# A change to a kernel

A Trainium2 kernel in raw Bass. Each change is traced through the code before it is run; then its result is given, and at the end why.

## The inputs

From the reference program:

~~~python
D_MODEL = 1024
BATCH = 1
SEQ = 1024
DEPTH = 2
DEC_BATCH = 8
DEC_SEQ = 8
PAST_LEN = 8192
PAGE_SIZE = 128
N_MIXERS = 2
N_ATT_LAYERS = (DEPTH + 1) // 2
N_DN_LAYERS = DEPTH // 2
EPS = 1e-6
N_HEADS = 8
HEAD_DIM = D_MODEL // N_HEADS
N_KV_HEADS = 2
GROUP = N_HEADS // N_KV_HEADS
ATT_WIDTH = N_HEADS * HEAD_DIM
IDX_HEADS = 8
IDX_DIM = 64
TOPK_MAX = 256
Q_BLOCK = 128
ATT_SIZES = (ATT_WIDTH, N_KV_HEADS * HEAD_DIM, N_KV_HEADS * HEAD_DIM, IDX_HEADS * IDX_DIM, IDX_DIM, IDX_HEADS, ATT_WIDTH)
ATT_IN = 2 * ATT_WIDTH + 2 * N_KV_HEADS * HEAD_DIM + IDX_HEADS * IDX_DIM + IDX_DIM + IDX_HEADS
DN_HEADS = 8
DN_DK = 128
DN_DV = 128
DN_WIDTH = DN_HEADS * DN_DV
CONV_W = 4
CONV_DIM = 2 * DN_HEADS * DN_DK + DN_WIDTH
CHUNK = 64
DN_IN = CONV_DIM + DN_WIDTH + 2 * DN_HEADS
kernel_name = 'dsa_gated_deltanet_hybrid_step'
_drawn_inputs = setup_inputs
def setup_inputs(seed: int = 0) -> dict:
    key = jax.random.key(seed)
    ks = jax.random.split(key, 24)
    n_pages = PAST_LEN // PAGE_SIZE
    n_pool = (5 * DEC_BATCH * n_pages) // 4
    def nrm(k, shape, scale=1.0):
        return scale * jax.random.normal(k, shape, jnp.float32)
    page_table = jax.random.permutation(ks[7], n_pool)[: DEC_BATCH * n_pages].reshape(DEC_BATCH, n_pages).astype(jnp.int32)
    dt = jnp.exp(jax.random.uniform(ks[20], (N_DN_LAYERS, DN_HEADS), jnp.float32, np.log(1e-3), np.log(1e-1)))
    return {
        'x_prompt': nrm(ks[0], (BATCH, SEQ, D_MODEL)),
        'x_sample': nrm(ks[1], (DEC_BATCH, DEC_SEQ, D_MODEL)),
        'cache_k': nrm(ks[2], (n_pool, PAGE_SIZE, N_ATT_LAYERS, N_KV_HEADS, HEAD_DIM)),
        'cache_v': nrm(ks[3], (n_pool, PAGE_SIZE, N_ATT_LAYERS, N_KV_HEADS, HEAD_DIM)),
        'cache_idx_k': nrm(ks[4], (n_pool, PAGE_SIZE, N_ATT_LAYERS, IDX_DIM)),
        'state_dn_S': nrm(ks[5], (DEC_BATCH, N_DN_LAYERS, DN_HEADS, DN_DK, DN_DV), 0.1),
        'state_dn_conv': nrm(ks[6], (DEC_BATCH, N_DN_LAYERS, CONV_W - 1, CONV_DIM)),
        'page_table': page_table,
        'att_norm': 1.0 + nrm(ks[8], (N_ATT_LAYERS, D_MODEL), 0.05),
        'att_w_in': nrm(ks[9], (N_ATT_LAYERS, D_MODEL, ATT_IN), D_MODEL ** -0.5),
        'att_q_gain': 1.0 + nrm(ks[10], (N_ATT_LAYERS, HEAD_DIM), 0.05),
        'att_k_gain': 1.0 + nrm(ks[11], (N_ATT_LAYERS, HEAD_DIM), 0.05),
        'att_ik_gain': 1.0 + nrm(ks[12], (N_ATT_LAYERS, IDX_DIM), 0.05),
        'att_w_out': nrm(ks[13], (N_ATT_LAYERS, ATT_WIDTH, D_MODEL), ATT_WIDTH ** -0.5),
        'dn_norm': 1.0 + nrm(ks[14], (N_DN_LAYERS, D_MODEL), 0.05),
        'dn_w_in': nrm(ks[15], (N_DN_LAYERS, D_MODEL, DN_IN), D_MODEL ** -0.5),
        'dn_conv_w': nrm(ks[16], (N_DN_LAYERS, CONV_W, CONV_DIM), CONV_W ** -0.5),
        'dn_A_log': jnp.log(jax.random.uniform(ks[17], (N_DN_LAYERS, DN_HEADS), jnp.float32, 1.0, 16.0)),
        'dn_dt_bias': dt + jnp.log(-jnp.expm1(-dt)),
        'dn_o_gain': 1.0 + nrm(ks[18], (N_DN_LAYERS, DN_DV), 0.05),
        'dn_w_out': nrm(ks[19], (N_DN_LAYERS, DN_WIDTH, D_MODEL), DN_WIDTH ** -0.5),
    }
def setup_inputs(seed=0):
    import zlib
    import numpy as np
    out = dict(_drawn_inputs(seed))
    spreads = {}
    factors = {'att_q_gain': 8.0}
    for name, (base, spread) in spreads.items():
        noise = np.random.default_rng([zlib.crc32(name.encode()), seed]).standard_normal(out[name].shape)
        drawn = base * np.exp(spread * noise) if base else spread * noise
        out[name] = __import__('jax').numpy.asarray(drawn.astype(out[name].dtype))
    for name, factor in factors.items():
        out[name] = (out[name] * factor).astype(out[name].dtype)
    return out
~~~

## The kernel

This version passes the check below. Parts that the changes do not touch are left out, as marked.

~~~python
from contextlib import ExitStack
import numpy as np
import concourse.bass as bass
from concourse import mybir
F32 = mybir.dt.float32
I32 = mybir.dt.int32
U32 = mybir.dt.uint32
ALU = mybir.AluOpType
ACT = mybir.ActivationFunctionType
AX = mybir.AxisListType
P = 128
DM = 1024
KT = DM // P
SEQ = 1024
NT = SEQ // P + 1
ROWS = NT * P
DB, DS = 8, 8
# ... lines 18 to 22 left out
H, G, HD = 8, 2, 128
# ... lines 24 to 38 left out
TOPK_IN = {"index": (0, 4), "index_late": (4, 15), "sample_scores": (15, 44), "heads": (34 + 32, len(SEARCH))}
# ... lines 40 to 73 left out
def prompt_topk(keep, junk, dve, link):
# ... lines 75 to 113 left out
    def run(first, last):
        for group, k in SEARCH[first:last]:
# ... lines 116 to 170 left out
        def sb(name, shape, dt=F32):
            return ctx.enter_context(nc.sbuf_tensor(name, shape, dt))
# ... lines 173 to 509 left out
def gather_keys(pool, d, keep, k_in, first, last):
    rows = d["cache_idx_k"].rearrange("n (j r) l e -> (n j) (r l e)", r=KEYS)
    for n in range(first, last):
# ... lines 513 to 523 left out
        def sb(name, shape, dt=F32):
            return ctx.enter_context(nc.sbuf_tensor(name, shape, dt))
# ... lines 526 to 655 left out
def head_project(nc, env, between):
# ... lines 657 to 659 left out
    with ExitStack() as ctx:
        def sb(name, shape, dt=F32):
            return ctx.enter_context(nc.sbuf_tensor(name, shape, dt))
# ... lines 663 to 930 left out
        def _(dve):
            toplink = env["topk_chain"]["link"]
            topk, first = prompt_topk(keep, junk, dve, toplink), TOPK_IN["heads"][0]
# ... lines 934 to 961 left out
            for n in range(5, m):
                topk(first + n - 5, first + n - 4)
# ... lines 964 to 977 left out
def extraction(env, sem):
# ... lines 979 to 981 left out
    def run(dve, first, last):
        link = state.setdefault("link", chain(dve, sem))
        for n in range(first, last):
# ... lines 985 to 1001 left out
        def sb(name, shape, dt=F32):
            return ctx.enter_context(nc.sbuf_tensor(name, shape, dt))
# ... lines 1004 to 1304 left out
        def sb(name, shape, dt=F32):
            return ctx.enter_context(nc.sbuf_tensor(name, shape, dt))
# ... lines 1307 to 1514 left out
def conv_attend(nc, env, between):
# ... lines 1516 to 1550 left out
    with ExitStack() as ctx:
        def sb(name, shape, dt=F32):
            return ctx.enter_context(nc.sbuf_tensor(name, shape, dt))
# ... lines 1554 to 1704 left out
        def _(pe):
# ... lines 1706 to 1807 left out
            def product(i, r, dst, left, right, first, last):
                for k in range(4):
                    ins = pe.matmul(dst, left[:, k, :], right[:, k, :], start=(first and k == 0), stop=(last and k == 3), skip_group_check=True)
# ... lines 1811 to 2155 left out
def dn_sample(nc, env):
# ... lines 2157 to 2164 left out
    with ExitStack() as ctx:
        def sb(name, shape, dt=F32):
            return ctx.enter_context(nc.sbuf_tensor(name, shape, dt))
# ... lines 2168 to 2237 left out
        def _(pool):
# ... lines 2239 to 2253 left out
            for b in range(DB):
                t = slice(b * DS, (b + 1) * DS)
                for w, first in ((0, H), (1, 0)):
                    link(pool.tensor_copy(spread[:, :, b, w, t], y[:, first:first + H, t]))
# ... lines 2258 to 2409 left out
def dn_scan(nc, env):
    d, keep = env["dram"], env["keep"]
    ident, beta, g = keep["ident"], keep["beta"], keep["g"]
    HG = H // 2
    BS = 16
    with ExitStack() as ctx:
        def sb(name, shape, dt=F32):
            return ctx.enter_context(nc.sbuf_tensor(name, shape, dt))
        def sem(name):
            return new_sem(nc, env, "sc_" + name)
        wo = keep["home"][:].rearrange("p (h n) -> p h n", h=H)
        S = sb("S_p", [P, H, HD])
        Ss = [keep["w_out_s"][:].rearrange("p a (b v) -> p (a b) v", v=HD), keep["S_s"][:]]
        qkv, gz, y = ([keep[f"{k}{i}"] for i in range(2)] for k in ("qkv_t", "gz_t", "y_t"))
        sq = keep["home"][:].rearrange("p (h b m) -> p h b m", h=H, b=DB)
        tri, blk, m1c, m2c, lev, bsel, i16, b16 = (keep[k] for k in FRONT)
        gsel = sb("gsel", [P, DB, H])
        eglS = sb("eglS", [P, DB, H])
        dec = sb("decay", [P, H, P])
        qk = sb("qk_decay", [P, 2, H, P])
        A = dec
        L = sb("L", [P, 2, H, P])
        T = sb("T", [P, H, P])
        flat = T[:].rearrange("p h c -> p (h c)")
        T32, TT32 = (flat[:, 256 * a:256 * a + 256].rearrange("p (h c) -> p h c", c=32) for a in range(2))
        T64 = flat[0:64, 512:].rearrange("p (h c) -> p h c", c=64)
        LN = H * NB
        Bb = sb("blk_in", [LN, 17 * BS])
        Xb = sb("blk_inv", [LN, 17 * BS])
        XbT = sb("blk_inv_t", [LN, BS, BS])
        prod = sb("blk_prod", [LN, 512])
        Mb = sb("blk_mid", [LN, 64])
        pk = sb("blk_packed", [P, 2, H, BS])
        TT = sb("TT", [P, 2, H, P])
        Y = sb("Y", [P, H, P])
        flat = Y[:].rearrange("p h c -> p (h c)")
        Y16, Y32 = (flat[:, 256 * a:256 * a + 256].rearrange("p (h c) -> p h c", c=32) for a in range(2))
        Y64 = flat[0:64, 512:].rearrange("p (h c) -> p h c", c=64)
        bv = sb("beta_v", [P, 2, H, P])
        kd = sb("k_decay", [P, 2, H, P])
        gcl = sb("gcl", [P, 2, NT, H])
        ngc = sb("ngc", [P, NT, H])
        ex = sb("exps", [P, 3, NT, H])
        nbe = sb("nbe", [P, 2, H])
        rhs = sb("rhs", [P, H, HD])
        qs = sb("qS_s", [P, H, HD])
        u = sb("u", [P, H, HD])
        o = sb("o_t", [P, H, HD])
        sqo = rhs
        sso = sb("ss_o", [P, H])
        rso = sb("rs_o", [P, H])
        mhalf = sb("mhalf_o", [P, H])
        ogT = sb("ogT_dn", [P, H, P])
        mgc = sb("minus_gc", [P, NT, H])
        ssk = sb("ss_qk", [P, 2, 2 * H])
        rqk = sb("r_qk", [P, 2, 2 * H])
        br = sb("beta_r", [P, 2, H])
        brr = sb("beta_rr", [P, 2, H])
        rq = sb("r_q", [P, 2, H])
        rqq = sb("r_qq", [P, 2, H])
        kdm = [sb("k_masked", [P, H, P]), Y]
        PA = ctx.enter_context(nc.psum_tensor("PA", [P, 4, 512], F32))
        PB = ctx.enter_context(nc.psum_tensor("PB", [P, 3, 512], F32))
        PY = ctx.enter_context(nc.psum_tensor("PY", [P, 512], F32))
        wo_in, qs_ok, half_ok = sem("wo_in"), sem("qs_ok"), sem("half_ok")
        front_in, q1_in, gy1_in, ss_in = (env["stores"][k] for k in ("front_in", "q1_in", "gy1_in", "ss_in"))
        in_ = [sem("in0"), sem("in1")]
        gz_in, y_in = [sem("gz_in0"), sem("gz_in1")], [sem("y_in0"), sem("y_in1")]
        fa, fb = sem("PA_filled"), sem("PB_filled")
        a_dve, a_act = sem("PA_read_dve"), sem("PA_read_act")
        b_dve, b_act = sem("PB_read_dve"), sem("PB_read_act")
        fy, y_dve = sem("PY_filled"), sem("PY_read")
        gvec_ok, ex_ok, ed_ok, L_ok, T1_ok = (sem(s) for s in ("gvec_ok", "ex_ok", "ed_ok", "L_ok", "T1_ok"))
        rn_ok, kd_ok, kraw_ok, sqk_ok = sem("rn_ok"), sem("kd_ok"), sem("kraw_ok"), sem("sqk_ok")
        dec_ok, eq_ok, rk_ok = sem("dec_ok"), sem("eq_ok"), sem("rk_ok")
        blk_out, blk_in, inv_ok, TT_ok, T_ok, diag_ok = (sem(s) for s in ("blk_out", "blk_in", "inv_ok", "TT_ok", "T_ok", "diag_ok"))
        inv_out, pk_in = [sem("inv_out0"), sem("inv_out1")], [sem("pk_in0"), sem("pk_in1")]
        sq_ok, ssr_ok, rso_ok, og_ok, kdm_ok, gsel_ok, s_zero = (
            sem(s) for s in ("sq_ok", "ssr_ok", "rso_ok", "og_ok", "kdm_ok", "gsel_ok", "s_zero"))
        st = [env["stores"][f"y2_out{u}"] for u in range(2)]
        s_out = env["stores"]["s_out"]
        dch, pch = sem("dve_chain"), sem("pool_chain")
        STEPS = (1, 2)
        EARLY = 6
        def lnum(n, l):
            return l if n == 0 else n + 2
        def strip(b):
            return slice(32 * b, 32 * b + 32)
        def inverse_done(n, r):
            return ra.turn[("dTT", 0, STEPS[-1], r) if n == 0 else ("dTT", n, 6)]
        ua, ub = [], []
        for n in range(NT):
            if n == 0:
                ua += [((what, n, r), a_dve) for what in ("kt", "qt") for r in range(2)]
                ua += [(("gc", n), a_dve), (("gs", n), a_act)]
            ua += [((what, n, r), a_dve) for what in ("R", "kk", "qk") for r in range(2)]
            ua += [(("vt", n, r), a_act) for r in range(2)]
            if n >= 2:
                ua += [(("qt", n, r), a_dve) for r in range(2)]
            if n == 0:
                ua += [(("L1", n, r), a_dve) for r in range(2)]
                ua += [((what, 1, r), a_dve) for what in ("kt", "qt") for r in range(2)]
            if n == 0:
                for l in STEPS:
                    ua += [(("Y", n, l, r), a_act) for r in range(2)]
                    for r in range(2):
                        ua.append((("dTT", n, l, r), a_dve))
                        if l < STEPS[-1]:
                            ua.append((("dT", n, l, r), a_dve))
            else:
                for l in (4, 5):
                    ua += [(("Y", n, l), a_act), (("dTT", n, l), a_dve), (("dT", n, l), a_dve)]
                if n + 1 < NT:
                    ua.append((("kt", n + 1, 0), a_dve))
                ua += [(("Y", n, 6), a_act)]
                if n + 1 < NT:
                    ua.append((("kt", n + 1, 1), a_dve))
                ua += [(("dTT", n, 6), a_dve)]
            if n == 0:
# ... lines 2529 to 2554 left out
        def in_turn(norm_in, prep, values, first, level, write, base, read_state, read_more, solve, tail, output):
# ... lines 2556 to 2558 left out
            first(0)
# ... lines 2560 to 2562 left out
            for n in range(NT):
                more = n + 1 < NT
                if more:
# ... lines 2566 to 2568 left out
                if more:
# ... lines 2570 to 2572 left out
                if more:
# ... lines 2574 to 2576 left out
                tail(n, more)
# ... lines 2578 to 2581 left out
        def write_blocks(eng, n, first, last):
            for b in range(first, last):
# ... lines 2584 to 2637 left out
        def _(pe):
# ... lines 2639 to 2688 left out
            def first(n):
# ... lines 2690 to 2695 left out
            def level(n, l):
                p = n % 2
                for r in range(2):
                    ra.claim(pe, ("Y", n, l, r))
                    pe.wait_ge(L_ok, lnum(n, l) + 1)
                    pe.wait_ge(a_dve, ra.turn["L1", n, r] if l == 1 else ra.turn["dTT", n, l - 1, r])
                    for h in range(HG):
                        hh = HG * r + h
                        ins = pe.matmul(a4(("Y", n, l, r))[:, h, :], L[:, lnum(n, l) % 2, hh, :], TT[:, p, hh, :], start=True, stop=True)
                    ins.then_inc(fa, 1)
                for r in range(2):
                    pe.wait_ge(a_act, ra.turn["Y", n, l, r])
# ... lines 2708 to 2712 left out
                    for h in range(HG):
                        hh = HG * r + h
                        ins = pe.matmul(a4(("dTT", n, l, r))[:, h, :], T[:, hh, :], Y[:, hh, :], start=True, stop=True)
                    ins.then_inc(fa, 1)
                    if l < STEPS[-1]:
                        ra.claim(pe, ("dT", n, l, r))
                        for h in range(HG):
                            hh = HG * r + h
                            ins = pe.matmul(a4(("dT", n, l, r))[:, h, :], Y[:, hh, :], T[:, hh, :], start=True, stop=True)
                        ins.then_inc(fa, 1)
            def middle16(n):
                ra.claim(pe, ("Y", n, 4))
                pe.wait_ge(L_ok, lnum(n, 4) + 1)
                pe.wait_ge(TT_ok, n)
                out = packed(("Y", n, 4), 32)
# ... lines 2728 to 2731 left out
            def join16(n):
                pe.wait_ge(a_act, ra.turn["Y", n, 4])
# ... lines 2734 to 2746 left out
            def middle32(n):
                ra.claim(pe, ("Y", n, 5))
                pe.wait_ge(a_dve, ra.turn["dTT", n, 4])
                out = packed(("Y", n, 5), 32)
# ... lines 2751 to 2754 left out
            def join32(n):
                pe.wait_ge(a_act, ra.turn["Y", n, 5])
# ... lines 2757 to 2768 left out
            def middle64(n):
                ra.claim(pe, ("Y", n, 6))
                pe.wait_ge(diag_ok, 2 * n - 1)
                pe.wait_ge(a_dve, ra.turn["dTT", n, 5])
                out = packed(("Y", n, 6), 64)
# ... lines 2774 to 2776 left out
            def join64(n):
                pe.wait_ge(a_act, ra.turn["Y", n, 6])
                pe.wait_ge(a_dve, ra.turn["dT", n, 5])
                ra.claim(pe, ("dTT", n, 6))
                out = packed(("dTT", n, 6), 64)
                for hh in range(H):
                    ins = pe.matmul(out[0:64, hh, :], T64[:, hh, :], Y64[:, hh, :], start=True, stop=True)
                ins.then_inc(fa, 1)
            def read_state(n):
                p = n % 2
                if n == 0:
                    pe.wait_ge(ss_in, 32)
                    for r in range(2):
                        rb.claim(pe, ("XS", n, r))
                        for h in range(HG):
                            hh = HG * r + h
                            for b in range(DB):
                                ins = pe.matmul(b4(("XS", n, r))[:, h, :], sq[:, hh, b, :], state(b, hh), start=(b == 0), stop=(b == DB - 1))
                        ins.then_inc(fb, 1)
                    return
                past_state(n, "kS", 0)
                past_state(n, "qS", 0)
                past_state(n, "kS", 1)
            def read_more(n):
                if 2 <= n + 1 < NT:
                    for r in range(2):
                        turn_in(n + 1, "qt", r)
                if n == NT - 1:
                    past_state(n, "qS", 1)
            def past_state(n, what, r):
                rb.claim(pe, (what, n, r))
                if n == 1:
                    pe.wait_ge(s_zero, 1)
                else:
                    pe.wait_ge(b_dve, rb.turn["Sn", n - 1, r])
                for h in range(HG):
                    hh = HG * r + h
                    ins = pe.matmul(b4((what, n, r))[:, h, :], qkv[n % 2][:, (H if what == "kS" else 0) + hh, :], S[:, hh, :], start=True, stop=True)
                ins.then_inc(fb, 1)
            def solve(n):
                p = n % 2
                for r in range(2):
                    rb.claim(pe, ("u", n, r))
                    pe.wait_ge(b_dve, rb.turn["kS" if n >= 1 else "XS", n, r])
                    pe.wait_ge(a_dve, inverse_done(n, r))
                    if n >= 1:
                        pe.wait_ge(diag_ok, 2 * n)
                    for h in range(HG):
                        hh = HG * r + h
                        ins = pe.matmul(b4(("u", n, r))[:, h, :], TT[:, p, hh, :], rhs[:, hh, :], start=True, stop=True)
                    ins.then_inc(fb, 1)
            def sums(n):
                p = n % 2
                for r in range(2):
                    rb.claim(pe, ("oi", n, r))
                    pe.wait_ge(b_act, rb.turn["u", n, r])
                    pe.wait_ge(a_dve, ra.turn["qk", n, r])
                    for h in range(HG):
# ... lines 2835 to 2843 stand in the diff
                        for h in range(HG):
                            hh = HG * r + h
                            ins = pe.matmul(b4(("Sn", 0, b, r))[:, h, :], kdm[b % 2][:, hh, :], u[:, hh, :], start=True, stop=True)
                        ins.then_inc(fb, 1)
            def states(n, r):
                if n == 0:
                    return
                pe.wait_ge(kd_ok, n + 1)
                rb.claim(pe, ("Sn", n, r))
                for h in range(HG):
                    hh = HG * r + h
                    ins = pe.matmul(b4(("Sn", n, r))[:, h, :], kd[:, n % 2, hh, :], u[:, hh, :], start=True, stop=True)
                ins.then_inc(fb, 1)
            def turned(n):
                for r in range(2):
                    rb.claim(pe, ("oT", n, r))
                    pe.wait_ge(og_ok if r else half_ok, n + 1)
                    for h in range(HG):
                        ins = pe.transpose(b4(("oT", n, r))[:, h, :], o[:, HG * r + h, :], ident[:])
                    ins.then_inc(fb, 1)
            def output(n, r, first=0, end=H):
                if first == 0:
                    if n == 0:
                        pe.wait_ge(wo_in, 16)
                    pe.wait_ge(b_act, rb.turn["oT", n, 1])
                    if 2 * n + r >= 1:
                        pe.wait_ge(y_dve, 2 * n + r)
                for h in range(first, end):
                    ins = pe.matmul(PY[:], ogT[:, h, :], wo[:, h, r * 512:(r + 1) * 512], start=(h == 0), stop=(h == H - 1))
                if end == H:
                    ins.then_inc(fy, 1)
            def tail(n, more):
                m = n + 1
                def outputs(first, end):
                    if n >= 1:
                        output(n - 1, 1, first, end)
# ... lines 2880 to 2887 stand in the diff
                    states(n, 1)
# ... lines 2889 to 2898 stand in the diff
                    keys_in(m + 1, 0)
                middle64(m)
                if m + 1 < NT:
                    keys_in(m + 1, 1)
                turned(n)
                join64(m)
            in_turn(norm_in, prep, values, first, level, nothing, nothing, read_state, read_more, solve, tail, output)
        @block.scalar
        def _(act):
            def norm_in(n):
                for what, r in FIRST:
                    take_in(n, what, r)
            def keys_in(n, r):
                if r == 0:
                    if n == 2:
                        act.wait_ge(kdm_ok, DB)
                    if n >= 3:
                        act.wait_ge(fb, rb.filled(("Sn", n - 2, 1)))
                take_in(n, "kt", r)
            def take_in(n, what, r):
                act.wait_ge(fa, ra.filled((what, n, r)))
                v = PA[:, ra.slot((what, n, r)), :]
                if what == "kt":
                    act.copy(kd[:, n % 2, hs(r), :], a4((what, n, r))).then_inc(kraw_ok, 1)
                    act.wait_ge(kraw_ok, 2 * n + r + 1)
                act.activation(v, v, ACT.Square).then_inc(sqk_ok, 1)
            def prep(n):
                p = n % 2
                if n == 0:
                    act.wait_ge(fa, ra.filled(("gs", n)))
                    act.activation(eglS[:].rearrange("p b h -> p (b h)"), PA[:, ra.slot(("gs", n)), 0:NS], ACT.Exp).then_inc(a_act, 1)
                if n == 0:
                    act.wait_ge(gvec_ok, 1)
                    act.activation(ex[:, 0:2, :, :], gcl[:], ACT.Exp)
                    act.activation(ex[:, 2, :, :], ngc[:], ACT.Exp).then_inc(ex_ok, 1)
                    act.wait_ge(ex_ok, 1)
                for r in range(2):
                    act.wait_ge(dec_ok, 2 * n + r + 1)
                    for h in range(HG * r, HG * r + HG):
                        ins = act.activation(dec[:, h, :], dec[:, h, :], ACT.Exp, bias=gcl[:, 0, n, h:h + 1], scale=-1.0)
                    ins.then_inc(ed_ok, 1)
                for r in range(2):
                    act.wait_ge(a_dve, ra.turn["R", n, r])
                    for h in range(HG * r, HG * r + HG):
                        ins = act.activation(qk[:, p, h, :], qk[:, p, h, :], ACT.Exp, bias=mgc[:, n, h:h + 1])
                    ins.then_inc(eq_ok, 1)
                for h in range(H):
                    ins = act.mul(kd[:, p, h, :], kd[:, p, h, :], ex[:, 2, n, h:h + 1])
                ins.then_inc(kd_ok, 1)
            def values(n):
                p = n % 2
                act.wait_ge(rk_ok, n + 1)
                for r in range(2):
                    act.wait_ge(fa, ra.filled(("vt", n, r)))
                    for h in range(HG):
# ... lines 2954 to 2960 left out
            def level(n, l):
                for r in range(2):
                    act.wait_ge(fa, ra.filled(("Y", n, l, r)))
                    act.copy(Y[:, hs(r), :], a4(("Y", n, l, r))).then_inc(a_act, 1)
            def middle16(n):
                act.wait_ge(fa, ra.filled(("Y", n, 4)))
                act.copy(Y16, packed(("Y", n, 4), 32)).then_inc(a_act, 1)
            def late_blocks(n):
                act.wait_ge(a_dve, ra.turn["dTT", n, 4])
                for b in (2, 3):
                    act.copy(TT[strip(b), n % 2, :, strip(b)], TT32[strip(b), :, :])
                act.wait_ge(a_dve, ra.turn["dT", n, 4])
                for b in (0, 1):
                    ins = act.copy(T64[strip(b), :, strip(b)], T32[strip(b), :, :])
                ins.then_inc(diag_ok, 1)
            def middle32(n):
                act.wait_ge(fa, ra.filled(("Y", n, 5)))
                for c in range(2):
                    ins = act.copy(Y32[strip(2 * c), :, :], packed(("Y", n, 5), 32)[strip(2 * c), :, :])
                ins.then_inc(a_act, 1)
            def early_blocks(n):
                for b in (0, 1):
                    ins = act.copy(TT[strip(b), n % 2, :, strip(b)], TT32[strip(b), :, :])
                ins.then_inc(diag_ok, 1)
            def middle64(n):
                act.wait_ge(fa, ra.filled(("Y", n, 6)))
                act.copy(Y64, packed(("Y", n, 6), 64)[0:64, :, :]).then_inc(a_act, 1)
            def read_state(n):
                p = n % 2
                for r in range(2):
                    if n == 0:
                        act.wait_ge(b_dve, rb.turn["XS", n, r])
                        for h in range(HG * r, HG * r + HG):
                            ins = act.mul(qs[0:NS, h, :], qs[0:NS, h, :], ex[0:NS, 0, n, h:h + 1])
                        ins.then_inc(qs_ok, 1)
                        continue
                    if r == 0:
                        take_past(n, 0)
            def read_more(n):
                if 2 <= n + 1 < NT:
                    for r in range(2):
                        take_in(n + 1, "qt", r)
                if n == NT - 1:
                    take_past(n, 1)
            def take_past(n, r):
                act.wait_ge(fb, rb.filled(("qS", n, r)))
                act.wait_ge(b_dve, rb.turn["oi", n - 1, r])
                for h in range(HG):
                    hh = HG * r + h
                    ins = act.mul(qs[:, hh, :], b4(("qS", n, r))[:, h, :], ex[:, 0, n, hh:hh + 1])
                ins.then_inc(b_act, 1)
            def solve(n):
                for r in range(2):
                    act.wait_ge(fb, rb.filled(("u", n, r)))
                    act.copy(u[:, hs(r), :], b4(("u", n, r))).then_inc(b_act, 1)
            def store_inverses(n):
                act.wait_ge(inv_ok, n)
                for w, src in ((1, XbT[:].rearrange("l i c -> l (i c)")), (0, Xb[:, 0:BS * BS])):
                    act.dma_start(d["inv_d"][n - 1, w].rearrange("h (b i) c -> (h b) (i c)", b=NB), src).then_inc(inv_out[w], 16)
            def load_inverses(n):
# ... lines 3021 to 3029 stand in the diff
            def squares(n):
                act.wait_ge(b_dve, rb.turn["oi", n, 1])
                if n >= 1:
                    act.wait_ge(ssr_ok, n)
                act.activation(sqo[:], o[:], ACT.Square).then_inc(sq_ok, 1)
            def turned(n):
                for r in range(2):
                    act.wait_ge(fb, rb.filled(("oT", n, r)))
                    act.copy(ogT[:, hs(r), :], b4(("oT", n, r))).then_inc(b_act, 1)
            def tail(n, more):
# ... lines 3040 to 3057 stand in the diff
                        keys_in(m + 1, 0)
                    middle64(m)
                    if m + 1 < NT:
                        keys_in(m + 1, 1)
                turned(n)
            in_turn(norm_in, prep, values, nothing, level, write, nothing, read_state, read_more, solve, tail, nothing)
        @block.gpsimd
        def _(pool):
            link = chain(pool, pch)
            def norm_in(n):
                if n != 1:
                    key_norms(n)
                    query_norms(n)
            def key_norms(n):
                p = n % 2
                pool.wait_ge(a_dve, ra.turn["kt", n, 1])
                link(pool.tensor_scalar(ssk[:, p, H:], ssk[:, p, H:], EPS, None, ALU.add))
                link(pool.tensor_tensor(rqk[:, p, H:], ssk[:, p, H:], mhalf[:], ALU.pow))
                link(pool.tensor_tensor(br[:, p, :], beta[:, n, :], rqk[:, p, H:], ALU.mult))
                pool.tensor_tensor(brr[:, p, :], br[:, p, :], rqk[:, p, H:], ALU.mult).then_inc(rk_ok, 1)
            def query_norms(n):
                p = n % 2
                pool.wait_ge(a_dve, ra.turn["qt", n, 1])
                link(pool.tensor_scalar(ssk[:, p, 0:H], ssk[:, p, 0:H], EPS, None, ALU.add))
                link(pool.tensor_tensor(rqk[:, p, 0:H], ssk[:, p, 0:H], mhalf[:], ALU.pow))
                link(pool.tensor_scalar(rq[:, p, :], rqk[:, p, 0:H], HD ** -0.5, None, ALU.mult))
                link(pool.tensor_tensor(rqq[:, p, :], rq[:, p, :], rq[:, p, :], ALU.mult))
                pool.tensor_scalar(rqq[:, p, :], rqq[:, p, :], 1.0 / HD, None, ALU.mult).then_inc(rn_ok, 1)
            pool.wait_ge(front_in, 16 * len(FRONT))
            pool.tensor_tensor(gsel[:], g[:, 0, :].unsqueeze(1).broadcast_to([P, DB, H]), bsel[:].unsqueeze(2).broadcast_to([P, DB, H]), ALU.mult).then_inc(gsel_ok, 1)
            def prep(n):
                if n == 0:
                    pool.memset(S[:], 0.0).then_inc(s_zero, 1)
                    link(pool.memset(TT[:, 1, :, :], 0.0))
                if n >= 1:
                    pool.wait_ge(fa, ra.filled(("dTT", 0, STEPS[-1], 1) if n == 1 else ("Y", n - 1, 4)))
                pool.wait_ge(a_dve, ra.turn["kk", n, 1])
                for l in ((0, 1) if n == 0 else (4,)):
                    off_diagonal(n, l)
            def off_diagonal(n, l):
                pool.tensor_tensor(L[:, lnum(n, l) % 2, :, :], A[:], lev[:, l, :].unsqueeze(1).broadcast_to([P, H, P]), ALU.mult).then_inc(L_ok, 1)
            def level(n, l):
                if n == 0 and l == 1:
                    pool.wait_ge(fa, ra.filled(("L1", n, 1)))
                    pool.wait_ge(T1_ok, 1)
                    off_diagonal(n, 2)
                    key_norms(1)
                    query_norms(1)
            def base(n):
                if n == 1:
                    link(pool.memset(T64[0:32, :, 32:64], 0.0))
                else:
                    pool.wait_ge(fa, ra.filled(("Y", n - 1, 5)))
                    pool.wait_ge(diag_ok, 2 * (n - 1))
                pool.wait_ge(pk_in[1], 16 * n)
# ... lines 3113 to 3124 left out
            def tail(n, more):
# ... lines 3126 to 3130 left out
        def _(dve):
# ... lines 3132 to 3142 left out
            def prep(n):
# ... lines 3144 to 3151 left out
                if n >= 2:
                    dve.wait_ge(fa, ra.filled(("Y", n - 1, 6)))
# ... lines 3154 to 3172 left out
            def first(n):
# ... lines 3174 to 3193 left out
                for what, v in (("dTT", TT32), ("dT", T32)):
                    dve.wait_ge(fa, ra.filled((what, n, 4)))
                    dve.tensor_tensor(v, v, packed((what, n, 4), 32), ALU.subtract).then_inc(a_dve, 1)
            def join32(n):
                dve.wait_ge(fa, ra.filled(("dTT", n, 5)))
                for c in (1, 0):
                    ins = dve.tensor_scalar(TT[strip(2 * c), n % 2, :, strip(2 * c + 1)], packed(("dTT", n, 5), 32)[strip(2 * c), :, :], -1.0, None, ALU.mult)
                ins.then_inc(a_dve, 1)
                dve.wait_ge(fa, ra.filled(("dT", n, 5)))
                dve.tensor_scalar(T64[strip(1), :, strip(0)], packed(("dT", n, 5), 32)[strip(1), :, :], -1.0, None, ALU.mult).then_inc(a_dve, 1)
            def join64(n):
                dve.wait_ge(fa, ra.filled(("dTT", n, 6)))
                dve.tensor_scalar(TT[0:64, n % 2, :, 64:], packed(("dTT", n, 6), 64)[0:64, :, :], -1.0, None, ALU.mult).then_inc(a_dve, 1)
            def base(n):
                def pairs(t, s, row, col):
                    v = t[:].rearrange("l (p r) -> l p r", r=34 * s)
                    return v[:, :, BS * row + col:BS * row + col + BS * s].rearrange("l p (i c) -> l p i c", c=BS)[:, :, :, 0:s]
                dve.wait_ge(blk_in, 16 * n)
                link(dve.tensor_copy(Xb[:, 0:BS * BS], i16[:]))
                link(dve.tensor_scalar(pairs(Xb, 1, 1, 0)[:, :, 0, :], pairs(Bb, 1, 1, 0)[:, :, 0, :], -1.0, None, ALU.mult))
                for s in (2, 4, 8):
                    k = BS // (2 * s)
                    mid = Mb[:, 0:k * s * s].rearrange("l (p i c) -> l p i c", p=k, c=s)
                    terms = ((pairs(Bb, s, s, 0), pairs(Xb, s, 0, 0), mid, False), (pairs(Xb, s, s, s), mid, pairs(Xb, s, s, 0), True))
                    for left, right, out, minus in terms:
                        if s == 8 and minus and n >= 2:
                            output(n - 2, 0, True)
                        for q in range(k):
                            v = prod[:, q * s ** 3:(q + 1) * s ** 3].rearrange("l (i c j) -> l i c j", i=s, c=s)
                            ins = dve.tensor_tensor(v, left[:, q].unsqueeze(2).broadcast_to([LN, s, s, s]),
                                                    right[:, q].rearrange("l j c -> l c j").unsqueeze(1).broadcast_to([LN, s, s, s]), ALU.mult)
                        link(ins)
                        link(dve.tensor_reduce(out, prod[:, 0:k * s ** 3].rearrange("l (p i c j) -> l p i c j", p=k, i=s, c=s), AX.X, ALU.add, negate=minus))
                dve.tensor_copy(XbT[:], Xb[:, 0:BS * BS].rearrange("l (i c) -> l c i", c=BS)).then_inc(inv_ok, 1)
            def read_state(n):
                p = n % 2
                m = NS if n == 0 else P
                if n == 0:
                    dve.memset(rhs[NS:, :, :], 0.0)
                    link(dve.memset(qs[NS:, :, :], 0.0))
                what = "kS" if n >= 1 else "XS"
                for r in range(2):
                    dve.wait_ge(fb, rb.filled((what, n, r)))
                    dve.wait_ge(a_act, ra.turn["vt", n, r])
                    if n == 0:
                        dve.tensor_copy(qs[0:NS, hs(r), :], b4((what, n, r))[NS:, :, :])
                    for h in range(HG):
                        hh = HG * r + h
                        ins = dve.scalar_tensor_tensor(rhs[0:m, hh, :], b4((what, n, r))[0:m, h, :], nbe[0:m, p, hh:hh + 1], bv[0:m, p, hh, :], ALU.mult, ALU.add)
                    ins.then_inc(b_dve, 1)
            def sums(n):
                for r in range(2):
                    dve.wait_ge(fb, rb.filled(("oi", n, r)))
                    if n == 0:
                        dve.wait_ge(qs_ok, r + 1)
# ... lines 3249 to 3256 stand in the diff
                            hh = HG * r + h
                            ins = dve.scalar_tensor_tensor(state(b, hh), state(b, hh), eglS[:, b, hh:hh + 1], b4(("Sn", 0, b, r))[:, h, :], ALU.mult, ALU.add)
                        ins.then_inc(b_dve, 1)
            def states(n, r):
                if n == 0:
                    return
                dve.wait_ge(fb, rb.filled(("Sn", n, r)))
                for h in range(HG):
                    hh = HG * r + h
                    ins = dve.scalar_tensor_tensor(S[:, hh, :], S[:, hh, :], ex[:, 1, n, hh:hh + 1], b4(("Sn", n, r))[:, h, :], ALU.mult, ALU.add)
                ins.then_inc(b_dve, 1)
            def norm(n):
                dve.wait_ge(sq_ok, n + 1)
                if n >= 1:
                    dve.wait_ge(rso_ok, n)
                dve.tensor_reduce(sso[:], sqo[:], AX.X, ALU.add).then_inc(ssr_ok, 1)
            def gated(n, r):
                p = n % 2
                if r == 0:
                    dve.wait_ge(rso_ok, n + 1)
                    if n == 1:
                        dve.wait_ge(gy1_in, 32)
                    if n >= 2:
                        dve.wait_ge(gz_in[p], loads(n))
                for h in range(HG * r, HG * r + HG):
                    ins = dve.scalar_tensor_tensor(o[:, h, :], o[:, h, :], rso[:, h:h + 1], gz[p][:, h * HD:(h + 1) * HD], ALU.mult, ALU.mult)
                ins.then_inc(og_ok if r else half_ok, 1)
            def output(n, r, in_base=False):
                p = n % 2
                if r == 0 and n + 2 < NT and not in_base:
                    return
                if n == 1:
                    dve.wait_ge(gy1_in, 32)
                if n >= 2:
                    dve.wait_ge(y_in[p], loads(n))
                dve.wait_ge(fy, 2 * n + r + 1)
                v = y[p][:, r * 512:(r + 1) * 512]
                dve.tensor_tensor(v, v, PY[:], ALU.add).then_inc(y_dve, 1)
# ... lines 3295 to 3302 stand in the diff
                    gated(n, 0)
                    gated(n, 1)
                    states(n, 0)
# ... lines 3306 to 3315 stand in the diff
                    output(n - 1, 1)
                if m + 1 < NT:
                    sum_in(m + 1, "kt", 0)
                states(n, 1)
                if m + 1 < NT:
                    sum_in(m + 1, "kt", 1)
                join64(m)
            def read_more(n):
                if 2 <= n + 1 < NT:
                    for r in range(2):
                        sum_in(n + 1, "qt", r)
            in_turn(norm_in, prep, nothing, first, level, nothing, base, read_state, read_more, nothing, tail, output)
def constants():
    p = np.arange(P)
    b2, h, t = p // 64, (p // 8) % 8, p % 8
    c = {"c_ident": np.eye(P)}
    col = np.arange(16)
    c["c_delta16"] = (b2[:, None] == col[None] // 8) & (t[:, None] == col[None] % 8)
    c["c_new_causal"] = np.where(2 * np.arange(4)[None] + (p[:, None] >= 64) <= t[:, None], 0.0, -BIG)
    c["c_e16"] = np.arange(16)[:, None] == p[None] // 8
    c["c_causal"] = np.where(p[None] <= p[:, None], 0.0, -BIG)
    c["c_j8"] = (p % 8)[:, None]
    c["c_parity"] = (p >= 64)[:, None]
    e = np.zeros((NS, 4, P))
    for tt in range(4):
        for r in range(P):
            e[16 * tt + r // 8, tt, r] = 1
    c["c_expand_q"] = e.reshape(NS, 4 * P)
    q, hh = p // 8, p % 8
    n = np.arange(32)
    ok = (hh[:, None] // GRP == n[None] // 16) & (q[:, None] // 8 == (n[None] % 16) // 8)
    c["c_new_allowed"] = np.where(ok, 0.0, -BIG)
    i, j = p[:, None], p[None]
    same = [i // DS == j // DS, np.ones((P, P), bool)]
    def two(f):
        return np.stack([f(m) for m in same], 1).reshape(P, 2 * P)
    c["c_tri"] = two(lambda m: (i <= j) & m)
    c["c_blk"] = two(lambda m: m)
    c["c_m1"] = two(lambda m: np.where((j < i) & m, 0.0, BIG))
    c["c_m2"] = two(lambda m: np.where((i <= j) & m, 0.0, -BIG))
    c["c_lev"] = np.stack([(i // (2 << l) == j // (2 << l)) & (i % (2 << l) >= 1 << l) & (j % (2 << l) < 1 << l) for l in range(7)], 1).reshape(P, 7 * P)
    c["c_i16"] = np.tile(np.eye(16).reshape(1, 256), (NS, 1))
    c["c_b16"] = i // 16 % 2 == np.arange(32)[None] // 16
    c["c_bsel"] = i // DS == np.arange(DB)[None]
    return {k: np.ascontiguousarray(v, dtype=np.float32) for k, v in c.items()}
def build(nc, d):
    with ExitStack() as ctx:
        def sb(name, shape, dt=F32, c=ctx):
            return c.enter_context(nc.sbuf_tensor(name, shape, dt))
        keep = {"ident": sb("ident", [P, P]), "beta": sb("beta", [P, NT, H]), "g": sb("g", [P, NT, H])}
        stores = {k: ctx.enter_context(nc.semaphore(k)) for k in (
            "st0", "st1", "ik_out0", "ik_out1", "iwl_out", "pa_once", "wz_in0", "dx_in0", "dx_in1", "dss_ok", "drs_ok", "dxn_ok", "wo_s_in0", "wo_s_in1", "xs_in", "dg_in", "ws_in0", "ws_in1", "ys_done", "front_in", "q1_in", "gy1_in", "ss_in", "nbs_out", "extract", "y1_out0", "y1_out1", "z_out0", "z_out1",
            "qkv_out0", "qkv_out1", "qkv_out2", "qkv_out3", "qkv_out4", "qkv_out5", "nb_out", "y2_out0", "y2_out1", "s_out")}
        env = {"dram": d, "keep": keep, "stores": stores, "sems": []}
        late = ctx.enter_context(ExitStack())
# ... lines 3371 to 3465 left out
~~~

## The check

Each version is built for the chip and then run in the instruction-level simulator with its race detector on. The run must end, and the outputs must be finite and agree with the reference within bounds. A version can fail by a data race, a semaphore race, a deadlock, NaN or inf, wrong values, a read of memory that it has not written, or a refusal by the build. The simulator fills memory that was never written with NaN and refuses most reads of bytes that still belong to an earlier tile. The race detector takes semaphore waits and drains, with what follows from them, as order. Queue order serves between TensorE's matmuls and transposes, except in the row-tile case below; on another engine it does not order a compute instruction's write after an earlier compute instruction's read, whatever the distance. It also counts as data races, when nothing orders them, two engines on one PSUM bank and 32-partition quadrant, reads included; two matmuls from different row tiles of one tiling mode into one bank and quadrant; and two Pool instructions in which different Q7 cores both read or both write the same 16 partitions, the cores being counted from each operand's start partition. A wait on an engine's compute instruction covers its earlier compute instructions. Most reads of SBUF or PSUM bytes last written under another tensor's name are refused, padding included.

## Change 1, to the kernel above

~~~diff
--- before.py
+++ after.py
@@ -2835,9 +2835,11 @@
                         hh = HG * r + h
                         ins = pe.matmul(b4(("oi", n, r))[:, h, :], qk[:, p, hh, :], u[:, hh, :], start=True, stop=True)
                     ins.then_inc(fb, 1)
-            def sampled_states():
+            def sampled_states(n, first, end):
+                if n > 0:
+                    return
                 pe.wait_ge(kd_ok, 1)
-                for b in range(DB):
+                for b in range(first, end):
                     pe.wait_ge(kdm_ok, b + 1)
                     for r in range(2):
                         rb.claim(pe, ("Sn", 0, b, r))
@@ -2880,8 +2882,7 @@
                 outputs(0, 2)
                 sums(n)
                 outputs(2, EARLY)
-                if n == 0:
-                    sampled_states()
+                sampled_states(n, 0, 3)
                 if not more:
                     outputs(EARLY, H)
                     states(n, 0)
@@ -2889,10 +2890,13 @@
                     turned(n)
                     return
                 middle16(m)
+                sampled_states(n, 3, 5)
                 states(n, 0)
                 join16(m)
+                sampled_states(n, 5, 7)
                 states(n, 1)
                 middle32(m)
+                sampled_states(n, 7, DB)
                 outputs(EARLY, H)
                 join32(m)
                 if m + 1 < NT:
@@ -3021,9 +3025,11 @@
                 for w in (1, 0):
                     act.wait_ge(inv_out[w], 16 * n)
                     act.dma_start(pk[:, w, :, :], d["inv_d"][n - 1, w].rearrange("h p c -> p h c")).then_inc(pk_in[w], 16)
-            def sampled_keys():
+            def sampled_keys(n, first, end):
+                if n > 0:
+                    return
                 act.wait_ge(kd_ok, 1)
-                for b in range(DB):
+                for b in range(first, end):
                     if b >= 2:
                         act.wait_ge(fb, rb.filled(("Sn", 0, b - 2, 1)))
                     act.mul(kdm[b % 2][:], kd[:, 0, :, :], bsel[:, b:b + 1]).then_inc(kdm_ok, 1)
@@ -3040,18 +3046,21 @@
                 m = n + 1
                 if more:
                     store_inverses(m)
-                if n == 0:
-                    sampled_keys()
+                sampled_keys(n, 0, 3)
                 if more:
                     load_inverses(m)
                 if n == 0:
                     squares(n)
+                sampled_keys(n, 3, 5)
                 if more:
                     middle16(m)
+                sampled_keys(n, 5, 7)
                 if n >= 1:
                     squares(n)
                 if more:
                     late_blocks(m)
+                sampled_keys(n, 7, DB)
+                if more:
                     middle32(m)
                     early_blocks(m)
                     if m + 1 < NT:
@@ -3249,8 +3258,10 @@
                     else:
                         dve.wait_ge(b_act, rb.turn["qS", n, r])
                     dve.tensor_tensor(o[:, hs(r), :], b4(("oi", n, r)), qs[:, hs(r), :], ALU.add).then_inc(b_dve, 1)
-            def sampled_states():
-                for b in range(DB):
+            def sampled_states(n, first, end):
+                if n > 0:
+                    return
+                for b in range(first, end):
                     for r in range(2):
                         dve.wait_ge(fb, rb.filled(("Sn", 0, b, r)))
                         for h in range(HG):
@@ -3295,8 +3306,7 @@
             def tail(n, more):
                 m = n + 1
                 sums(n)
-                if n == 0:
-                    sampled_states()
+                sampled_states(n, 0, 3)
                 if not more:
                     output(n - 1, 1)
                     norm(n)
@@ -3306,10 +3316,13 @@
                     states(n, 1)
                     return
                 corners(m)
+                sampled_states(n, 3, 5)
                 norm(n)
                 join16(m)
+                sampled_states(n, 5, 7)
                 states(n, 0)
                 gated(n, 0)
+                sampled_states(n, 7, DB)
                 join32(m)
                 gated(n, 1)
                 if n >= 1:
~~~

### Trace

1. The hunks, in order.
 - PE `sampled_states(n, first, end)`: now takes a range and returns for n > 0. It touches `kd_ok`, `kdm_ok`, PB turns ("Sn",0,b,r), `kdm[b % 2]`, `u` and `fb`.
 - PE `tail`: blocks 0-2 stand before `middle16`, 3-4 after it, 5-6 after `join16`, 7 after `middle32`.
 - ACT `sampled_keys(n, first, end)`: same kind of range. It touches `kd`, `bsel`, `kdm` and `kdm_ok`.
 - ACT `tail`: 0-2 after `store_inverses`, 3-4 after `squares(0)`, 5-6 after `middle16`, 7 between `late_blocks` and `middle32`; `if more:` is repeated.
 - DVE `sampled_states(n, first, end)`: a range over reads of PB and updates of `state(b, hh)`.
 - DVE `tail`: 0-2 after `sums`, 3-4 after `corners`, 5-6 after `join16`, 7 after `gated(n, 0)`.

2. Ranges and counts. Each engine covers (0,3), (3,5), (5,7), (7,8), which is b = 0..7 once each. NT is 9, so at n = 0 `more` is true and none of the four calls is skipped by the early return. ACT makes 8 increments of `kdm_ok`, matching `pe.wait_ge(kdm_ok, b + 1)` up to 8 and `act.wait_ge(kdm_ok, DB)` in `keys_in(2, 0)`. The repeated `if more:` encloses the same calls as before. This closes.

3. Are the PB turns still taken in list order? The `ub` list is among lines left out. Between blocks at n = 0 PE runs `middle16`, `join16`, `states(0, r)`, `middle32`. The first, second and fourth claim from `ra` and increment `fa`; `states` returns at once for n = 0. The `rb` sequence is therefore oi, Sn 0..7, oT, as before. On DVE, `corners` is called before block 3, `norm` increments `ssr_ok`, `join16` increments `a_dve`, and `gated` increments `half_ok`. Among the printed ones no `b_dve` increment slips between the Sn ones. The order of `fb` and `b_dve` counts holds; the body of `corners` is left out.

4. Do the engines wait in a circle? PE S0-S2 need K0-K2 from ACT and D0-D2 from DVE to free banks. Both stand ahead of anything depending on m = 1. PE `middle16(1)` waits for the inverse blocks, which need ACT `load_inverses(1)`; that does not stand behind block 3. K3 waits for `("Sn",0,1,1)` and K4 for `("Sn",0,2,1)`, both before PE `middle16`. S3 and S4 need K3, K4, and D3, D4 stand before DVE `join16`. K5 and K6 come after ACT `middle16`, which needs only the fa count made before S3. K7 follows `late_blocks(1)`, which waits for DVE `join16`, itself ahead of D5. K7 needs S5, and S5 needs K5 and bank releases by D3-D4 or so. DVE `gated(0, 0)` waits on `rso_ok`, which stems from `norm(0)`, already issued; the Pool tail that supplies it is left out. No circle appears in the printed lines.

5. Who owns the bytes of `kdm`? The declaration is `kdm = [sb("k_masked", [P, H, P]), Y]`. Odd b use `Y` itself, all 1024 floats per partition. The level buffers are views of the same tensor: `Y16` is floats 0-255, `Y32` is 256-511, `Y64` is partitions 0-63, floats 512 on. In the old order all eight blocks preceded PE `middle16(1)`, so the fa count that ACT `middle16` awaits covered every PE read of `Y` as a key buffer. The new order mixes the two uses.

6. Question: when ACT writes `Y16` in `middle16(1)`, has PE finished reading `Y` for b = 3?
 - PE order: S0, S1, S2, `middle16(1)` with its increment of `fa` for ("Y",1,4), S3, S4, `join16(1)`.
 - S3 reads `kdm[3 % 2]` = `Y`: `pe.matmul(b4(("Sn", 0, b, r))[:, h, :], kdm[b % 2][:, hh, :], u[:, hh, :], ...)`, for hh = 0..7. hh = 0 and 1 are floats 0-255 of `Y`.
 - ACT order: K3 writes `Y` and raises `kdm_ok` to 4. K4 waits `act.wait_ge(fb, rb.filled(("Sn", 0, 2, 1)))`, writes `k_masked`, and raises `kdm_ok` to 5. Next comes `middle16`: `act.wait_ge(fa, ra.filled(("Y", n, 4)))`, then `act.copy(Y16, ...)`.
 - The fa value was reached by a matmul issued before S3. The fb value of K4 is S2's, also before S3. The first wait on ACT that covers S3 is K5's, on `("Sn", 0, 3, 1)`, and K5 comes after the copy.

 So after K3 ACT can write `Y16` while PE is still to read, or is reading, heads 0 and 1 of block 3's masked keys. S3 additionally waits for banks released by DVE, which is busy with `corners`, so the overlap is wide. A wait on fa for an earlier matmul says nothing of a later one. The access pair is ordered by nothing printed on either engine.

7. The reverse direction at K5. K5 waits for Sn 0,3,1 and then writes all of `Y`, `Y16` included. PE `join16(1)` stands after S4, so the fb count of S3 does not cover it. Its matmul lines are left out, but its wait on `a_act` for ("Y",1,4) is printed, and `join64` shows the pattern of using the Y view as moving operand. K5 thus has no order against that read. This pair leans on left-out lines, so step 6 remains the firm one.

8. Block 7. K7 writes `Y` after waiting for Sn 0,5,1. PE runs `middle32(1)`, then S7, which reads `Y`. ACT then runs `middle32(1)`, waiting only for fa of ("Y",1,5), which PE makes before S7, and writes `Y32`, floats 256-511, which are heads 2 and 3 of S7's keys. The same fault occurs a second time. K7 over `Y16` is safe, since S5 follows `join16` on PE.

9. Other shared buffers. `kd[:, 0]` is read by K0-K7 and next rewritten by ACT `keys_in(2, 0)`, after K7 on ACT, behind `kdm_ok` 8. `u` is rewritten by ACT `solve(1)`, behind fb counts that follow S7. `qs` and `sqo` are not touched by the moved blocks. `dec` and `T` views are not operands of them. These close.

10. Weighing. Counts, turn order and progress hold. The overlay `kdm[1]` = `Y` does not: ACT writes `Y16` and `Y32` with waits that precede PE's reads of blocks 3 and 7. The missing order exists on every schedule, and the detector goes by order, so the expected first failure is a data race on `Y` between an ACT write and a PE read. Wrong states or inverses would be the consequence on values, met later.

Verdict before the run: it fails with a data race (chance of passing: 3 in 100).

### Result

The version failed with a data race.

~~~text
RaceCondition: Single-core race (core 0)
WRITE(Y) without proper synchronization with prior op READ(Y) which is PE instruction #3716, but this WRITE is only synchronized with PE instructions through #3715.
Prior Instruction I-11547 :  PE Matmult wait:S[sc_PB_read_dve]>=8 out=[dt.float32@PB_set:[[1536, 128], [1, 128]]] in=[dt.float32@u_set:[[1024, 128], [1, 128]], dt.float32@Y_set:[[1024, 128], [1, 128]]] start_tensor_calc=True stop_tensor_calc=True tile_size=(128, 128) tile_position=(0, 0) 
Current Instruction I-14343 : ACT TensorCopy wait:S[sc_PA_filled]>=39 out=[dt.float32@Y_set:[[1024, 128], [1, 256]]] in=[dt.float32@PA_set+1024:[[2048, 128], [1, 256]]]  update:S[sc_PA_read_act]++1
~~~

## Trying a fix

Step 6 found it: PE #3716, waiting `PB_read_dve>=8`, is block 3's first matmul on `Y`; the ACT write of 256 floats is `Y16` in `middle16(1)`, covered only through #3715. The patch orders that pair, and also the pairs of steps 7 and 8.

~~~diff
--- before.py
+++ after.py
@@ -2969,4 +2969,6 @@
             def middle16(n):
                 act.wait_ge(fa, ra.filled(("Y", n, 4)))
+                if n == 1:
+                    act.wait_ge(fb, rb.filled(("Sn", 0, 3, 1)))
                 act.copy(Y16, packed(("Y", n, 4), 32)).then_inc(a_act, 1)
             def late_blocks(n):
@@ -2980,4 +2982,6 @@
             def middle32(n):
                 act.wait_ge(fa, ra.filled(("Y", n, 5)))
+                if n == 1:
+                    act.wait_ge(fb, rb.filled(("Sn", 0, 7, 1)))
                 for c in range(2):
                     ins = act.copy(Y32[strip(2 * c), :, :], packed(("Y", n, 5), 32)[strip(2 * c), :, :])
@@ -3033,4 +3037,6 @@
                     if b >= 2:
                         act.wait_ge(fb, rb.filled(("Sn", 0, b - 2, 1)))
+                    if b == 5:
+                        act.wait_ge(fa, ra.filled(("dT", 1, 4)))
                     act.mul(kdm[b % 2][:], kd[:, 0, :, :], bsel[:, b:b + 1]).then_inc(kdm_ok, 1)
             def squares(n):
~~~

Each ACT write of `Y` now follows the PE reads of its previous contents: block 3 before `Y16`, `join16(1)` before K5, block 7 before `Y32`. PE reaches each awaited matmul without needing the ACT write that waits for it, so no printed circle arises. No counts or space change. What remains is the left-out Pool tail: if it wants all states before raising `rso_ok`, DVE stops in `gated(0, 0)` before block 7. That is a modest risk. Chance of passing: 80 in 100.

The patched version passed the check.

The run confirms that ordering those pairs clears the race and that the left-out Pool tail does not deadlock in the simulator; the patched version was not run on a chip. The patch cures the fault, with two waits that cover more than they must. The `r` = 0 counts would cover the heads under `Y16` and `Y32`. That `("dT", 1, 4)` ends the reads in `join16` is a guess at left-out lines, though the printed `ua` list puts that turn last of the two. That #3716 belongs to block 3 is inferred from its wait of 8, since the `ub` list is left out. No hunk was tested alone.

## Why change 1 failed

The deciding rule, from the check's text, is that a wait on an engine's compute instruction covers its earlier compute instructions; it says nothing of later ones. Originally all eight blocks preceded `middle16(1)` on PE, so its `fa` wait covered their reads of `Y`. The change puts block 3 after it on PE, and ACT still writes `Y16` behind the same wait. A chip would be exposed too: the Trainium skill's big-picture page calls unsynced concurrent access to the same memory a real hazard. No run showed wrong output.

The trace in hindsight. The forecast before the first run was right. Steps 5 and 6 decided it, naming block 3's read of `Y` and ACT's `Y16` copy.
Step 4 is false in "Both stand ahead of anything depending on m = 1": ACT runs `store_inverses(m)`, which waits `inv_ok`, before K0. It also likely overstates the bank waits: with three banks taken in turn, S0-S2 need D0 and the first half of D1, not D2.
Step 6 is false in "S3 additionally waits for banks released by DVE, which is busy with `corners`": with the printed wait of 8 and three banks taken in turn, S3 needs counts 8 and 9, raised by D1 and D2 before `corners`.
Step 7 rested on left-out `join16` matmuls, as it said. The failing run settles step 6's pair only. The hazards of steps 7 and 8 were not reported; the patched version puts a wait before each, so its pass does not show that either would have been reported without one. That pass also closes the deadlock doubt of step 4 in the simulator, for the patched version.

To carry over. When a block of work is interleaved with later stages on several engines, list every buffer aliased between them and check that each overwrite is ordered after the last read of the bytes it replaces, in the new order. A wait gives that order when it is met by that read itself or, for a compute instruction's read, by a later compute instruction of the reading engine, directly or through waits on another engine.
